# A change to a kernel

A Trainium2 kernel in raw Bass. Each change is traced through the code before it is run; then its result is given, and at the end why.

## The inputs

From the reference program:

~~~python
D_MODEL = 1024
BATCH = 1
SEQ = 256
DEPTH = 1
SSM_WIDTH = D_MODEL // 2
SSM_GROUP = 16
SSM_GROUPS = SSM_WIDTH // SSM_GROUP
SSM_STATE = 64
DT_MIN = 1e-3
DT_MAX = 1e-1
ATTN_HEADS = 8
HEAD_DIM = 64
ATTN_WIDTH = ATTN_HEADS * HEAD_DIM
MOBA_BLOCK = 256
MOBA_TOPK = 3
Q_CHUNK = 64
ROPE_THETA = 500000.0
ROT_DIM = HEAD_DIM // 4
IN_WIDTH = SSM_WIDTH + 3 * ATTN_WIDTH + 2 * D_MODEL
N_EXPERTS = 32
TOP_K = 4
D_FF = D_MODEL
SWIGLU_LIMIT = 7.0
SWIGLU_ALPHA = 1.702
EXPERT_ROWS = 256
RMS_EPS = 1e-5
kernel_name = 'hybrid_s5_moba_moe_block'
_drawn_inputs = setup_inputs
def setup_inputs(seed: int = 0) -> dict:
    key = jax.random.key(seed)
    ks = jax.random.split(key, 32)
    f32 = jnp.float32
    L, D, G, P, C = DEPTH, D_MODEL, SSM_GROUPS, SSM_STATE, SSM_GROUP
    def nrm(k, shape, scale):
        return jax.random.normal(k, shape, f32) * scale
    u01 = jax.random.uniform(ks[8], (L, G), f32)
    return {
        'x': nrm(ks[0], (BATCH, SEQ, D), 1.0),
        'c': nrm(ks[1], (BATCH, D), 1.0),
        'w_ada': nrm(ks[2], (L, D, 6 * D), D ** -0.5),
        'b_ada': nrm(ks[3], (L, 6 * D), 0.01),
        'g_mix': 1.0 + nrm(ks[4], (L, D), 0.01),
        'w_in': nrm(ks[5], (L, D, IN_WIDTH), D ** -0.5),
        'ssm_a_re': -0.5 + nrm(ks[6], (L, G, P), 0.01),
        'ssm_a_im': math.pi * jnp.arange(P, dtype=f32) + nrm(ks[7], (L, G, P), 0.01),
        'ssm_log_dt': math.log(DT_MIN) + u01 * (math.log(DT_MAX) - math.log(DT_MIN)),
        'ssm_b_re': nrm(ks[9], (L, G, P, C), (2 * C) ** -0.5),
        'ssm_b_im': nrm(ks[10], (L, G, P, C), (2 * C) ** -0.5),
        'ssm_c_re': nrm(ks[11], (L, G, C, P), (2 * P) ** -0.5),
        'ssm_c_im': nrm(ks[12], (L, G, C, P), (2 * P) ** -0.5),
        'ssm_d': nrm(ks[13], (L, SSM_WIDTH), 1.0),
        'w_glu': nrm(ks[14], (L, SSM_WIDTH, 2 * D), SSM_WIDTH ** -0.5),
        'w_attn_o': nrm(ks[15], (L, ATTN_WIDTH, D), ATTN_WIDTH ** -0.5),
        'w_out': nrm(ks[16], (L, D, D), D ** -0.5),
        'g_ffn': 1.0 + nrm(ks[17], (L, D), 0.01),
        'w_router': nrm(ks[18], (L, D, N_EXPERTS), D ** -0.5),
        'b_router': nrm(ks[19], (L, N_EXPERTS), 0.01),
        'w_gu': nrm(ks[20], (L, N_EXPERTS, D, 2 * D_FF), D ** -0.5),
        'b_gu': nrm(ks[21], (L, N_EXPERTS, 2 * D_FF), 0.01),
        'w_down': nrm(ks[22], (L, N_EXPERTS, D_FF, D), D_FF ** -0.5),
        'b_down': nrm(ks[23], (L, N_EXPERTS, D), 0.01),
        'g_final': 1.0 + nrm(ks[24], (D,), 0.01),
    }
def setup_inputs(seed=0):
    import zlib
    import numpy as np
    out = dict(_drawn_inputs(seed))
    spreads = {}
    factors = {'g_mix': 6.193,
     'ssm_a_re': 64.0,
     'ssm_log_dt': 20.947,
     'ssm_b_re': 22.472,
     'ssm_b_im': 32.195,
     'ssm_c_re': 25.152,
     'ssm_c_im': 22.018,
     'b_gu': 40.565,
     'b_down': 56.534,
     'g_final': 33.396,
     'ssm_a_im': 5.989,
     'g_ffn': 6.719,
     'b_router': 6.316}
    for name, (base, spread) in spreads.items():
        noise = np.random.default_rng([zlib.crc32(name.encode()), seed]).standard_normal(out[name].shape)
        drawn = base * np.exp(spread * noise) if base else spread * noise
        out[name] = jnp.asarray(drawn.astype(out[name].dtype))
    for name, factor in factors.items():
        out[name] = (out[name] * factor).astype(out[name].dtype)
    return out
~~~

## The kernel

This version passes the check below. Parts that the changes do not touch are left out, as marked.

~~~python
from contextlib import ExitStack
import numpy as np
import concourse.bass as bass
from concourse import mybir
F32 = mybir.dt.float32
I32 = mybir.dt.int32
ALU = mybir.AluOpType
ACT = mybir.ActivationFunctionType
AX = mybir.AxisListType
P = 128
D = 1024
T = 256
TT = T // P
KD = D // P
W = D // 2
KW = W // P
HEADS, HD = 8, 64
G, N, C = 32, 64, 16
ST = G * N // P
EXPERTS, TOPK = 32, 4
CAP = 64
OVER = 15
ITEMS = EXPERTS + OVER
# ... lines 24 to 67 left out
def build(nc, x, c, w_ada, b_ada, g_mix, w_in, a_re, a_im, log_dt, b_re, b_im, c_re, c_im, ssm_d,
# ... lines 69 to 73 left out
    def sem(name):
        return ctx.enter_context(nc.semaphore(name))
    ring = sb("ring", [P, SLOTS, SLOT])
    x_tok = sb("x_tok", [P, TT, D])
    xn_tok = sb("xn_tok", [P, TT, D])
# ... lines 79 to 87 left out
    stat = sb("stat", [P, 4, TT])
# ... lines 89 to 100 left out
    v_tok = cut(TT * W).rearrange("p (i n) -> p i n", i=TT)
# ... lines 102 to 106 left out
    CT = cut(2 * KW * P).rearrange("p (r m n) -> p r m n", r=2, m=KW)
    gates = z.rearrange("p b r n -> p (b r n)")
    gate_mix, gate_ffn = gates[:, 0:D], gates[:, D:D + D // 2]
# ... lines 110 to 121 left out
    mx = sb("mx", [P, 2, 8])
# ... lines 123 to 138 left out
    def stored(k):
        return slice(P * (KW * (k % 2) + k // 2), P * (KW * (k % 2) + k // 2) + P)
# ... lines 141 to 157 left out
    xpart = zone[:, 12288:15360].bitcast(BF16).rearrange("p (c i d) -> p c i d", c=3, i=TT)
    hg = gates[:, 1536:2048].rearrange("p (f s) -> p f s", f=KD)
    modrow = gates[:, 1536:2048]
    ada_sum = {1: merged_at, 2: hT.rearrange("p k t -> p (k t)")}
    late = hT.rearrange("p k t -> p (k t)")
    gate, up, sig, act_ = (late[:, 512 * j:512 * j + 512] for j in range(4))
    squares = tmp.rearrange("p r n -> p (r n)")
    actT = tmp[:, 0, :].rearrange("p (j h s) -> p j h s", j=4, h=2)
    ysb = tmp[:, 1, :]
    pick = ptmp[:, 0:TT * CAP // 2].bitcast(BF16).rearrange("p (i s) -> p i s", i=TT)
    hotb = ptmp[:, CAP:2 * CAP]
    pick32 = ptmp[:, 2 * CAP:3 * CAP]
    wr2 = ptmp[:, 256:512].rearrange("p (k e) -> p k e", k=KD)
    gfin = xn_tok[:, 0, :]
    poswt, pickwT = xn_tok[:, 1, 0:2 * T], xn_tok[:, 1, 2 * T:3 * T]
    brow = cst[:, C_COS:C_COS + D]
    rowT = brow[3 * EXPERTS:P, 0:2 * T].rearrange("p (j t) -> p j t", j=2)
    wr = probs[:, 0:256].rearrange("p (k e) -> p k e", k=KD)
    rt = probs[:, 256:640].rearrange("p (j i e) -> p j i e", j=6, i=TT)
    lg = probs[:, 640:704].rearrange("p (i e) -> p i e", i=TT)
    brt = probs[:, 704:736]
    top = probs[:, 736:752].rearrange("p (i n) -> p i n", i=TT)
    rs = probs[:, 752:760].rearrange("p (i n) -> p i n", i=TT)
    chunk = probs[:, 760:768]
    hot = sb("hot", [P, 3, 48])
    posI = sb("posI", [P, TT, COLS])
    slotI = sb("slotI", [P, COLS])
    itab = sb("itab", [1, 48], I32)
    icnt = sb("icnt", [1, 2], I32)
    ps = ctx.enter_context(nc.psum_tensor("ps", [P, 8, 512], F32))
    arrived = [sem(f"arrived{s}") for s in range(SLOTS)]
    gu_in = [sem(f"gu_in{s}") for s in range(2 * 4)]
# ... lines 190 to 195 stand in the diff
        hD_sb hA_sb proj_sb bu_up scanned xs_set xs_read rot_up rot_read rope_set sc_up negmax expd probs
        probsT_up probsT_sb o_up o_sb mod2_sb row_up row_sb y_skip gelu sig_ga sig_gb sigb_set ya_set
        yb_used merged out_up x1 sq2 xn2 x2T_up h2_sb logit_up top_set ex_set sel_set pos_up pos_sb pos_half rT_up
        rT_sb extra_set cum_up hot_set item_up item_sb hotb_set pick_set hg_up hg_sb gated sig_set
        act_set y_sb pw_up pw_sb pwT_set actT_up actT_sb comb_up comb_add sq3 fin_out
        curve_set angle_set pick_half hg_half up_c gate_s xh_set xr_set xm_set rstd_set
        x_split scale1_set turn turned row_max sqsum2 lnD lnA lnP
        cond_half ada_used Bsum_set mask_set phase_hi scale2_set hgl_up hgl_sb sums_set""".split()
    S = {n: sem(n) for n in names}
    def linker(eng, s):
        count = [0]
        def link(ins):
            count[0] += 1
            ins.then_inc(s, 1)
            eng.wait_ge(s, count[0])
        return link
    def square(eng, link, n, own):
        a, b = ecos[:, own, n // 2:n // 2 + 1], esin[:, own, n // 2:n // 2 + 1]
        c1, s1 = ecos[:, own, n + 1:n + 2], esin[:, own, n + 1:n + 2]
        link(eng.tensor_tensor(c1, a, a, ALU.mult))
        link(eng.tensor_tensor(s1, b, b, ALU.mult))
        link(eng.tensor_tensor(ecos[:, own, n:n + 1], c1, s1, ALU.subtract))
        link(eng.tensor_tensor(c1, a, b, ALU.mult))
        link(eng.tensor_tensor(esin[:, own, n:n + 1], c1, c1, ALU.add))
    def double(eng, link, n, own, scratch):
        w = min(ST // 2, 512 // n)
        for s in range(own.start, own.stop, w):
            shape = [P, w, n - 1]
            cn, sn = (e[:, s:s + w, n:n + 1].to_broadcast(shape) for e in (ecos, esin))
            ct, st = ecos[:, s:s + w, 1:n], esin[:, s:s + w, 1:n]
# ... lines 226 to 232 left out
    LOW, HIGH = slice(0, ST // 2), slice(ST // 2, ST)
    def first_phase(eng, link, own):
        link(eng.memset(ecos[:, own, 0:1], 1.0))
        link(eng.memset(esin[:, own, 0:1], 0.0))
        link(eng.tensor_copy(ecos[:, own, 1:2], sprm[:, 1, own].unsqueeze(2)))
        link(eng.tensor_copy(esin[:, own, 1:2], sprm[:, 2, own].unsqueeze(2)))
    def kp(w):
        return w.rearrange("(k p) n -> p k n", p=P)
    ada, win, glu, wao, wo = kp(w_ada[0]), kp(w_in[0]), kp(w_glu[0]), kp(w_attn_o[0]), kp(w_out[0])
    def several(kind, *numbers):
        return [(kind, n) for n in numbers]
    order = several("first", 0, 1, 2, 3) + several("in", 0, 2) + several("first", 4, 5, 6, 7) + several("in", 1, *range(3, 15))
    order += several("ada", 0, 1, 2) + several("in", 15) + several("ada", 3, 4, 5) + several("ao", 0, 1) + several("ada", 6, 7)
    order += several("glu", 0, 1) + several("ada", 8, 9, 10) + several("glu", 2, 3) + several("ada", *range(11, 16)) + several("out", 0, 1, 2, 3)
    place = {o: n for n, o in enumerate(order)}
    PRE = len(order)
    use_order = several("first", 0, 1, 2, 3) + several("in", 0) + several("first", 4, 5, 6, 7) + several("in", 2, 1, *range(3, 16))
    use_order += several("ao", 0, 1) + several("glu", 0, 1, 2, 3) + several("out", 0, 1, 2, 3)
    done = {o: n + 1 for n, o in enumerate(use_order)}
    USED = len(use_order)
    def source(kind, n):
        if kind == "first":
            half, sc, k4 = n // 4, n % 4 // 2, n % 2
            return ada[:, 4 * k4:4 * k4 + 4, D * sc + W * half:D * sc + W * half + W]
        if kind == "ada":
            return ada[:, n % KD:n % KD + 1, 2 * D * (1 + n // KD):2 * D * (2 + n // KD)]
        if kind == "in":
            return win[:, 4 * (n % 2):4 * (n % 2) + 4, W * (n // 2):W * (n // 2) + W]
        if kind == "ao":
            return wao[:, :, W * n:W * n + W]
        if kind == "glu":
            j = (0, 2, 1, 3)[n]
            return glu[:, :, W * j:W * j + W]
        return wo[:, 2 * n:2 * n + 2, :]
    PROJ_BANK = (0, 2, 0, 2, 0, 0, 0, 4)
    ROT_BANK = (2, 0)
    MOD_BANK = {1: 6, 2: 2}
# ... lines 270 to 276 stand in the diff
        assert n % SLOTS < SLOTS - 1
        return ring[:, n % SLOTS:n % SLOTS + 2, :].rearrange("p s n -> p (s n)")
    gu_slots = [qkov, bcxs, pair(PRE - 12), pair(PRE - 10), ecos_at, merged_yb, pair(PRE - 4), pair(PRE - 2)]
    dn_slots = [pair(PRE - 8), pair(PRE - 6)]
    def gu_slot(par, j):
        return gu_slots[GU_PIECES * par + j].rearrange("p (k n) -> p k n", k=2)
    def dn_slot(j):
        return dn_slots[j].rearrange("p (k n) -> p k n", k=4)
    def slot(n, k):
        return ring[:, n % SLOTS, :].rearrange("p (k n) -> p k n", k=k)
    with nc.Block() as block:
        @block.sync
        def _(sp):
            sp.dma_start(rows[R_C:R_C + KD, :], c.rearrange("a (k p) -> (a k) p", p=P)).then_inc(S["rows_in"], 16)
            sp.dma_start(ident, const[:, C_ID:C_ID + P]).then_inc(S["rows_in"], 16)
            sp.dma_start(x_tok[:, :, :], x[0].rearrange("(i p) d -> p i d", p=P)).then_inc(S["x_in"], 16)
            def wait_free(n):
                if n >= SLOTS:
                    kind, number = order[n - SLOTS]
                    if kind == "ada":
                        sp.wait_ge(S["ada_used"], number + 1)
                    else:
                        sp.wait_ge(w_used, done[kind, number])
            def load_piece(n):
                kind, number = order[n]
                src = source(kind, number)
                wait_free(n)
                sp.dma_start(slot(n, src.shape[1]), src).then_inc(arrived[n % SLOTS], 16)
            def gu_rows(e):
                return w_gu[0, bass.ds(e, 1)].rearrange("e (a p b) n -> p (e a) b n", p=P, b=2)
            def dn_rows(e):
                return w_down[0, bass.ds(e, 1)].rearrange("e (h p q) n -> p (e h) q n", h=2, p=P)
            def load_gu(e, par, j):
                sp.dma_start(gu_slot(par, j), gu_rows(e)[:, j]).then_inc(gu_in[GU_PIECES * par + j], 16)
            def load_dn(e, j):
                sp.dma_start(dn_slot(j), dn_rows(e)[:, j]).then_inc(dn_in[j], 16)
            def half_gu(e, j, b):
                sp.dma_start(gu_slot(e, j)[:, b:b + 1, :], gu_rows(e)[:, j, b:b + 1]).then_inc(gu_in[GU_PIECES * e + j], 16)
            def half_dn(j, b):
                sp.dma_start(dn_slot(j)[:, 2 * b:2 * b + 2, :], dn_rows(0)[:, j, 2 * b:2 * b + 2]).then_inc(dn_in[j], 16)
            for n in range(place["in", 3] + 1):
                load_piece(n)
            sp.dma_start(cst[:, P:], const[:, P:]).then_inc(S["const_in"], 16)
            for r, (b, cc) in enumerate(((b_re, c_re), (b_im, c_im))):
                sp.dma_start(b_in[:, r], b[0].rearrange("(s q) p c -> (q p) s c", q=2)).then_inc(S["const_in"], 16)
                sp.dma_start(c_in[:, r], cc[0].rearrange("(m g) c p -> (g c) m p", m=KW)).then_inc(S["const_in"], 16)
            for n in range(place["in", 3] + 1, place["glu", 0]):
                load_piece(n)
            sp.wait_ge(S["sc_up"], HEADS // 2)
            half_gu(0, 0, 0)
            for n in range(place["glu", 0], place["ada", 8]):
                load_piece(n)
            sp.wait_ge(S["xs_read"], KW)
            half_gu(0, 1, 0), half_gu(0, 1, 1)
            for n in range(place["ada", 8], place["out", 0]):
                load_piece(n)
            sp.wait_ge(w_used, done["ao", 1])
            half_gu(0, 0, 1)
            for n in range(place["out", 0], PRE):
                load_piece(n)
            for j in range(4):
                wait_free(PRE + j)
                half_gu(0, 2 + j // 2, j % 2)
            for j in range(4):
                wait_free(PRE + 4 + j)
                half_dn(j // 2, j % 2)
            sp.wait_ge(S["merged"], 2)
            half_gu(1, 0, 0), half_gu(1, 0, 1), half_gu(1, 1, 1)
            for j in range(4):
# ... lines 346 to 353 stand in the diff
                for j in range(DN_PIECES):
                    sp.wait_ge(w_used, i * PASS + (USED - PASS + GU_PIECES + j + 1))
                    load_dn(e, j)
            with sp.Fori(1, AHEAD) as q:
                next_gu(2 * q, 2 * q, 0)
# ... lines 359 to 365 stand in the diff
                next_gu(2 * q + 1, 2 * q + 1, 1)
            def last_gu(e, j, b, s):
                sp.dma_start(gu_slot(1, j)[:, b:b + 1, :], gu_rows(e)[:, j, b:b + 1]).then_inc(s, 16)
            def last_dn(e, j, b, s):
                sp.dma_start(dn_slot(j)[:, 2 * b:2 * b + 2, :], dn_rows(e)[:, j, 2 * b:2 * b + 2]).then_inc(s, 16)
            z = EXPERTS - 1
            next_dn(z - 2, z - 2)
            next_gu(z - 1, z - 1, 0)
            next_dn(z - 1, z - 1)
            for j in range(GU_PIECES):
                sp.wait_ge(w_used, z * PASS + (USED - 2 * PASS + j + 1))
                if j < GU_PIECES - 1:
                    load_gu(z, 1, j)
                else:
                    last_gu(z, j, 0, gu_in[GU_PIECES + j]), last_gu(z, j, 1, last_gu_in)
            for j in range(DN_PIECES):
                sp.wait_ge(w_used, z * PASS + (USED - PASS + GU_PIECES + j + 1))
                if j < DN_PIECES - 1:
                    load_dn(z, j)
                else:
                    last_dn(z, j, 0, dn_in[j]), last_dn(z, j, 1, last_dn_in)
            sp.wait_ge(S["item_sb"], 5)
            count = sp.value_load(icnt[0:1, 0:1], min_val=EXPERTS, max_val=ITEMS)
            with sp.If(count > EXPERTS):
                with sp.Fori(EXPERTS // 2, (ITEMS + 1) // 2) as q:
                    for par in range(2):
                        with sp.If(2 * q + par < count):
# ... lines 393 to 403 stand in the diff
            mm = nc.tensor.matmul
            def take(kind, number):
                n = place[kind, number]
                pe.wait_ge(arrived[n % SLOTS], 16 * (n // SLOTS + 1))
                return n
            pe.wait_ge(S["rows_in"], 32)
            nc.tensor.transpose(ps[:, 1, 0:KD], rows[0:KD, :], cst[0:KD, C_ID:C_ID + KD]).then_inc(S["cols_up"], 1)
            pe.wait_ge(S["cond_set"], 1)
            def first_products(a):
                half, sc, k4 = a // 4, a % 4 // 2, a % 2
                w = slot(take("first", a), 4)
                for kk in range(4):
                    k = 4 * k4 + kk
                    for j in range(4):
                        last = mm(ps[32 * j:32 * j + 32, 5 + half, P * sc:P * sc + P], condb[:, k, :], w[:, kk, P * j:P * j + P],
                                  start=(k == 0), stop=(k == KD - 1), skip_group_check=True)
                last.then_inc(w_used, 1)
            def first_columns(half):
                pe.wait_ge(S["modrow_sb"], half + 1)
                for cb in range(2):
                    last = nc.tensor.transpose(ps[:, 5 + half, P * cb:P * cb + P], first_row[half][:, P * cb:P * cb + P], ident)
                last.then_inc(S["modT_up"], 1)
            def x_columns(half):
                for k in range(4 * half, 4 * half + 4):
                    for i in range(TT):
                        last = nc.tensor.transpose(xT_bank(k)[:, P * i:P * i + P], xn_tok[:, i, P * k:P * k + P], ident)
                last.then_inc(S["xT_up"], 1)
            first_products(0)
            pe.wait_ge(more_rows_in, 80)
            nc.tensor.transpose(ps[:, 0, 0:R_WIDE], rows[:, :], cst[0:R_WIDE, C_ID:C_ID + R_WIDE])
# ... lines 434 to 439 left out
            pe.wait_ge(S["xn1"], TT)
# ... lines 441 to 448 left out
            def proj(g, h, part=(0, 1, 2, 3), ms=(0, 1, 2, 3)):
# ... lines 450 to 452 left out
                if h == 0 and part[0] == 0:
# ... lines 454 to 468 left out
                for kk in part:
# ... lines 470 to 472 left out
                    if g == 3:
                        for i in range(TT):
# ... lines 475 to 479 left out
                if part[-1] == 3 and ms[-1] == 3:
# ... lines 481 to 553 left out
            def weigh(p):
# ... lines 555 to 557 left out
                for i in range(TT):
# ... lines 559 to 612 left out
            def gate_row(n):
                pe.wait_ge(S["mod2_sb"], n + 1)
                for k in range(KD):
                    t = (GT1, GT2)[n] + k
                    rows, bank = (slice(0, P), 6 + k // 4) if n == 0 else (slice(CAP * (k // 4), CAP * (k // 4) + CAP), 2)
                    own = ps[rows, bank, 2 * P * (k // 2 % 2):2 * P * (k // 2 % 2) + 2 * P].rearrange("p (n b) -> p b n", b=2)[:, k % 2]
                    last = mm(own, mod[:, t:t + 1].to_broadcast([P, rows.stop - rows.start]), ident, start=True, stop=True, skip_group_check=True)
# ... lines 620 to 655 left out
            def gate_up_biases():
                for h in range(2):
                    for b in range(2):
                        own = slice(EXPERTS * b, EXPERTS * b + EXPERTS)
                        mm(ps[CAP * h:CAP * h + CAP, b, :], hotb[own, :], brow[own, 512 * h:512 * h + 512],
                           start=True, stop=False, skip_group_check=True)
            def router_columns(i, ks):
                for k in ks:
                    last = nc.tensor.transpose(x2T_bank(i, k), wide_order(x_tok[:, i, :])[:, k // 2, k % 2, :], ident)
# ... lines 665 to 750 left out
            pe.wait_ge(S["sel_set"], TT)
# ... lines 752 to 760 left out
            def expert_counts():
                for i in range(TT):
                    for a in range(0, P, EXPERTS):
                        last = mm(ps[a:a + EXPERTS, 6, 0:1], sel[:, i, :], ones[:, 0:1],
                                  start=(i == 0), stop=(i == TT - 1), skip_group_check=True)
                last.then_inc(S["pos_up"], 1)
            def gather():
                for f in range(KD):
                    for i in range(TT):
                        for c in range(3):
                            last = mm(ps[:, 2, CAP * f:CAP * f + CAP], xpart[:, c, i, stored(f)], pick[:, i, :],
                                      start=(i == 0 and c == 0), stop=(i == TT - 1 and c == 2), skip_group_check=True)
                last.then_inc(S["hg_up"], 1)
            def further_items():
                own = slice(3 * EXPERTS, P)
                pe.wait_ge(S["pos_sb"], 2)
                for j, src in enumerate((rt[:, 1], rt[:, 2])):
                    for i in range(TT):
                        last = mm(ps[own, 3, T * j + P * i:T * j + P * i + P], src[:, i, :], ident, start=True, stop=True,
# ... lines 780 to 787 left out
            def item_table():
                own = slice(3 * EXPERTS, P)
                pe.wait_ge(S["hot_set"], 1)
                for i in range(TT):
                    for a in (0, CAP):
                        t = P * i + a
                        mm(ps[a:a + CAP, 4, 16 * i:16 * i + OVER], rowT[:, 0, t:t + CAP], hot[own, 0, EXPERTS:ITEMS], start=True, stop=False,
                           skip_group_check=True)
                        mm(ps[a:a + CAP, 4, 16 * i:16 * i + OVER], ones[own, 0:CAP], hot[own, 1, EXPERTS:ITEMS], start=False, stop=True,
                           skip_group_check=True)
                mm(ps[:, 4, 2 * CAP:2 * CAP + OVER], ones[own, :], hot[own, 1, EXPERTS:ITEMS], start=True, stop=True, skip_group_check=True)
# ... lines 799 to 809 left out
            def combine(i, t):
# ... lines 811 to 813 left out
                for h in range(2):
                    pe.wait_ge(S["comb_add"], i * 4 + max(2 * t + h - 1, 0))
                    half = slice(CAP * h, CAP * h + CAP)
                    mm(ps[:, 6 + h, :], pickwT[half, P * t:P * t + P], ysb[half, :], start=True, stop=True).then_inc(S["comb_up"], 1)
            def item(i, par, turn, first=False, last_expert=False):
# ... lines 819 to 824 left out
                for j in range(GU_PIECES):
# ... lines 826 to 831 left out
                    pe.wait_ge(gu_in[GU_PIECES * par + j], turn * 16 + 16)
                    w = gu_slot(par, j)
                    for kk in range(2):
                        if last_expert and j == GU_PIECES - 1 and kk == 1:
                            pe.wait_ge(last_gu_in, 16)
                        for b in range(2):
                            for h in range(2):
                                last = mm(ps[CAP * h:CAP * h + CAP, b, :], hg[:, 2 * j + kk, :],
                                          w[:, kk, D * b + 512 * h:D * b + 512 * h + 512],
                                          start=False, stop=(j == GU_PIECES - 1 and kk == 1), skip_group_check=True)
# ... lines 842 to 846 left out
                if not last_expert:
                    pe.wait_ge(S["pick_set"], i + 2)
                    if first:
                        pe.wait_ge(S["x_split"], TT)
# ... lines 851 to 855 left out
                own = slice(2 * EXPERTS, 3 * EXPERTS)
                for h in range(2):
                    last = mm(ps[CAP * h:CAP * h + CAP, 3, :], hotb[own, :], brow[own, 512 * h:512 * h + 512],
                              start=True, stop=False, skip_group_check=True)
                if first:
                    last.then_inc(S["comb_up"], 2 * TT)
# ... lines 862 to 882 left out
            with pe.Fori(0, EXPERTS // 2 - 1) as q:
# ... lines 884 to 887 left out
            count = pe.value_load(icnt[0:1, 0:1], min_val=EXPERTS, max_val=ITEMS)
            with pe.If(count > EXPERTS):
                pe.wait_ge(S["pick_set"], EXPERTS + 1)
                gather()
                with pe.Fori(EXPERTS // 2, (ITEMS + 1) // 2) as q:
                    for par in range(2):
                        with pe.If(2 * q + par < count):
                            item(2 * q + par, par, q + 1)
            pe.wait_ge(S["y_sb"], count)
            pe.wait_ge(S["pwT_set"], count)
            pe.wait_ge(S["comb_add"], count * 4)
            for t in range(TT):
                for h in range(2):
                    half = slice(CAP * h, CAP * h + CAP)
                    mm(ps[:, LAST_BANK[t] + h, :], pickwT[half, P * t:P * t + P], ysb[half, :], start=True, stop=True).then_inc(S["comb_up"], 1)
        @block.scalar
        def _(act):
# ... lines 905 to 909 left out
            act.dma_start(rows[R_ADA:R_ADA + 2 * KD, :], ada_bias[0:2 * D].rearrange("(k p) -> k p", p=P)).then_inc(more_rows_in, 16)
            act.dma_start(wide_rows[0:4 * KW, :], ada_bias[2 * D:6 * D].rearrange("(k p) -> k p", p=2 * P)).then_inc(more_rows_in, 16)
# ... lines 912 to 922 left out
            nc.scalar.activation(sprow[:, 7, :], sprow[:, 6, :], ACT.Sin, scale=0.5).then_inc(S["curve_set"], 1)
            act.wait_ge(S["x_in"], 16)
            act.wait_ge(S["lnD"], 1)
            for i in range(TT):
                link(nc.scalar.activation(hT[:, 4 * i:4 * i + 4, :].rearrange("p k t -> p (k t)"), x_tok[:, i, :], ACT.Square,
                                          accum_out=stat[:, 0, i:i + 1]))
            nc.scalar.activation(stat[:, 1, :], stat[:, 0, :], ACT.Sqrt, bias=stat[:, 3, 0:1], scale=1.0 / D).then_inc(S["sq1"], 1)
# ... lines 930 to 933 left out
            def first_hidden(half):
# ... lines 935 to 937 left out
                for k in (4 * half + 2, 4 * half + 3):
                    nc.scalar.activation(hT[:, k, :], xT_bank(k), ACT.Identity,
                                         bias=mod[:, SH1 + k:SH1 + k + 1], scale=scale1[:, k:k + 1]).then_inc(S["hA_sb"], 1)
# ... lines 941 to 948 left out
            def head_pair(p):
                act.wait_ge(S["negmax"], p + 1)
                for h in range(2):
                    for j, (a, b) in enumerate(((0, P), (P, 3 * P))):
                        c = 2 * j + h
                        nc.scalar.activation(prob[:, h, a:b], ps[:, 2 + h, a:b], ACT.Exp, bias=mx[:, p % 2, c:c + 1],
                                             scale=HD ** -0.5, accum_out=mx[:, p % 2, 4 + c:5 + c]).then_inc(S["expd"], 1)
                act.wait_ge(S["sums_set"], p + 1)
                for h in range(2):
                    for j, (a, b) in enumerate(((0, P), (P, 3 * P))):
                        c = 4 + 2 * j + h
                        nc.scalar.activation(prob[:, h, a:b], prob[:, h, a:b], ACT.Copy, scale=mx[:, p % 2, c:c + 1]).then_inc(S["probs"], 1)
# ... lines 961 to 967 left out
            for r in range(2):
                for q in range(2):
                    nc.scalar.activation(Cblk[:, r, :, q, :], c_in[:, r], ACT.Copy,
                                         scale=cst[:, C_MC + q:C_MC + q + 1]).then_inc(S[f"Cblk{r}_set"], 1)
            for r in range(2):
                act.wait_ge(S["Bsum_set"], r + 1)
                for q in range(2):
                    nc.scalar.activation(Bblk[:, r, :, q, :], b_sum(r), ACT.Copy,
                                         scale=cst[:, C_MB + q:C_MB + q + 1]).then_inc(S["Bblk_set"], 1)
# ... lines 977 to 979 left out
            for r in range(2):
                act.wait_ge(S[f"CT{r}_up"], 1)
                nc.scalar.activation(CT[:, r].rearrange("p m n -> p (m n)"), ps[:, 4 + 2 * r, :], ACT.Copy,
                                     scale=(1.0 if r == 0 else -1.0)).then_inc(S[f"CT{r}_sb"], 1)
# ... lines 984 to 994 left out
            for j in range(2):
                act.dma_start(brow[EXPERTS * j:EXPERTS * j + EXPERTS, :], b_gu[0, :, D * j:D * j + D]).then_inc(S["late_in"], 16)
# ... lines 997 to 1020 left out
            nc.scalar.activation(squares, x_tok[:, 0, :], ACT.Square, accum_out=stat[:, 0, 0:1]).then_inc(S["sqsum2"], 1)
            act.wait_ge(S["sqsum2"], 1)
            nc.scalar.activation(stat[:, 1, 0:1], stat[:, 0, 0:1], ACT.Sqrt, bias=stat[:, 3, 0:1], scale=1.0 / D).then_inc(S["sq2"], 1)
# ... lines 1024 to 1028 left out
            nc.scalar.activation(halves(xpart[:, 0, 0]), odd_last(x_tok[:, 0, :]), ACT.Copy, scale=stat[:, 2, 0:1]).then_inc(S["xh_set"], 1)
# ... lines 1030 to 1032 left out
            nc.scalar.activation(squares[:, 0:512], x_tok[:, 1, 0:512], ACT.Square, accum_out=mx[:, 0, 0:1]).then_inc(S["sqsum2"], 1)
            act.wait_ge(S["sqsum2"], 2)
            nc.scalar.activation(mx[:, 0, 2:3], mx[:, 0, 0:1], ACT.Identity, bias=stat[:, 3, 0:1], scale=1.0 / D).then_inc(S["sqsum2"], 1)
# ... lines 1036 to 1038 left out
            nc.scalar.activation(squares[:, 512:1024], x_tok[:, 1, 512:1024], ACT.Square, accum_out=mx[:, 0, 1:2]).then_inc(S["sqsum2"], 1)
# ... lines 1040 to 1042 left out
            nc.scalar.activation(stat[:, 1, 1:2], mx[:, 0, 1:2], ACT.Sqrt, bias=mx[:, 0, 2:3], scale=1.0 / D).then_inc(S["sq2"], 1)
            act.wait_ge(S["rstd_set"], 2)
            nc.scalar.activation(halves(xn_tok[:, 1, :]), odd_last(x_tok[:, 1, :]), ACT.Copy, scale=stat[:, 2, 1:2]).then_inc(S["sq2"], 1)
            act.wait_ge(S["sq2"], 3)
            nc.scalar.copy(xpart[:, 0, 1], xn_tok[:, 1, :]).then_inc(S["xh_set"], 1)
            for i in range(TT):
                act.wait_ge(S["top_set"], i + 1)
                nc.scalar.activation(rt[:, 3, i, :], lg[:, i, :], ACT.Exp, bias=rs[:, i, 0:1]).then_inc(S["ex_set"], 1)
            act.wait_ge(S["xr_set"], 2)
            nc.scalar.copy(xpart[:, 1, 1], xn_tok[:, 1, :]).then_inc(S["xm_set"], 1)
            act.wait_ge(S["rT_up"], 1)
            nc.scalar.copy(brow[3 * EXPERTS:P, 0:2 * T], ps[3 * EXPERTS:P, 3, :]).then_inc(S["rT_sb"], 1)
            act.wait_ge(S["x_split"], TT)
            act.dma_start(gfin, g_final.rearrange("(a d) -> a d", a=1).to_broadcast([P, D])).then_inc(S["gfin_in"], 16)
            def item(i, first=False):
                for g in range(2):
                    pair = slice(2 * P * g, 2 * P * g + 2 * P)
                    act.wait_ge(S["gated"], i * 2 + (g + 1))
                    nc.scalar.activation(sig[:, pair], gate[:, pair], ACT.Sigmoid, scale=ALPHA).then_inc(S["sig_set"], 1)
                for j in range(2):
                    act.wait_ge(S["actT_up"], i * 2 + (j + 1))
                    nc.scalar.copy(actT[:, 2 * j:2 * j + 2].rearrange("p j h s -> p (j h s)"),
                                   ps[:, j, 0:T]).then_inc(S["actT_sb"], 1)
                act.wait_ge(S["pw_up"], i + 1)
                if first:
                    act.wait_ge(S["x_split"], TT)
                else:
                    act.wait_ge(S["pwT_set"], i)
                nc.scalar.copy(poswt, ps[:, 5, :]).then_inc(S["pw_sb"], 1)
            item(0, first=True)
            with act.Fori(1, EXPERTS) as i:
                item(i)
            act.wait_ge(S["item_sb"], 5)
            count = act.value_load(icnt[0:1, 0:1], min_val=EXPERTS, max_val=ITEMS)
            with act.If(count > EXPERTS):
                with act.Fori(EXPERTS, ITEMS) as i:
                    with act.If(i < count):
                        item(i)
# ... lines 1081 to 1096 stand in the diff
            link = linker(pool, S["lnP"])
            pool.wait_ge(S["sprm_sb"], 1)
            first_phase(nc.gpsimd, link, HIGH)
            for n in (2, 4, 8, 16, 32):
                square(nc.gpsimd, link, n, HIGH)
                double(nc.gpsimd, link, n, HIGH, (xs[:, 0, 0], xs[:, 0, 1]))
            square(nc.gpsimd, link, T // 4, HIGH)
            double(nc.gpsimd, link, T // 4, HIGH, (xs[:, 0, 0], xs[:, 0, 1]))
            square(nc.gpsimd, link, T // 2, HIGH)
            pool.wait_ge(S["phases"], 1)
            double(nc.gpsimd, link, T // 2, HIGH, (xs[:, 0, 0], xs[:, 0, 1]))
            pool.engine_nop().then_inc(S["phase_hi"], 1)
            pool.wait_ge(S["const_in"], 80)
            pool.wait_ge(w_used, done["first", 7])
            nc.gpsimd.tensor_copy(identb, ident).then_inc(S["mask_set"], 1)
            nc.gpsimd.tensor_copy(maskb, cst[:, C_CAUSAL:C_CAUSAL + P]).then_inc(S["mask_set"], 1)
            for j in range(8):
                b = j % 2
                zr, zi = z[:, b, 0, :].rearrange("p (s t) -> p s t", s=2), z[:, b, 1, :].rearrange("p (s t) -> p s t", s=2)
                cs, sn = ecos[:, 2 * j:2 * j + 2, :], esin[:, 2 * j:2 * j + 2, :]
                xr, xi = xs[:, b, 0, :].rearrange("p (s t) -> p s t", s=2), xs[:, b, 1, :].rearrange("p (s t) -> p s t", s=2)
                t = ptmp[:, :].rearrange("p (s t) -> p s t", s=2)
                pool.wait_ge(S["scanned"], 4 * j + 4)
                if j >= 2:
                    pool.wait_ge(S["xs_read"], j // 2)
                link(nc.gpsimd.tensor_tensor(xr, zr, cs, ALU.mult))
                link(nc.gpsimd.tensor_tensor(t, zi, sn, ALU.mult))
                link(nc.gpsimd.tensor_tensor(xr, xr, t, ALU.subtract))
                link(nc.gpsimd.tensor_tensor(xi, zr, sn, ALU.mult))
                link(nc.gpsimd.tensor_tensor(t, zi, cs, ALU.mult))
# ... lines 1127 to 1129 left out
        def _(dve):
            link = linker(dve, S["lnD"])
            V = nc.vector
            link(V.memset(stat[:, 3, :], EPS))
# ... lines 1134 to 1164 left out
            for part in parts + [rest]:
                link(V.scalar_tensor_tensor(row(6), row(8), -float(part), row(6), ALU.mult, ALU.add))
# ... lines 1167 to 1176 left out
            link(V.reciprocal(row(10), row(10)))
            dve.wait_ge(S["sq1"], 1)
            link(V.reciprocal(stat[:, 2, :], stat[:, 1, :]))
            for i in range(TT):
                V.tensor_scalar(xn_tok[:, i, :], x_tok[:, i, :], stat[:, 2, i:i + 1], None, ALU.mult).then_inc(S["xn1"], 1)
# ... lines 1182 to 1194 left out
            def first_modulation(half):
# ... lines 1196 to 1199 left out
                k4 = slice(4 * half, 4 * half + 4)
# ... lines 1201 to 1229 left out
            def rotary(n):
# ... lines 1231 to 1233 left out
                for b in range(2):
                    t = tmp[:, b, :].rearrange("p (m t) -> p m t", m=2)
                    own = dst[:, 2 * b:2 * b + 2, :]
# ... lines 1237 to 1242 left out
                    link(V.tensor_tensor(own, own, cos, ALU.mult))
                    last = V.tensor_tensor(own, own, t, ALU.add)
# ... lines 1245 to 1276 left out
            def largest(p):
                b = p % 2
                dve.wait_ge(S["sc_up"], p + 1)
                V.tensor_reduce(mx[:, b, 0:2], ps[:, 2:4, 0:P], AX.X, ALU.max).then_inc(S["row_max"], 1)
                V.tensor_reduce(mx[:, b, 2:4], ps[:, 2:4, P:3 * P], AX.X, ALU.max).then_inc(S["row_max"], 1)
                dve.wait_ge(S["row_max"], 2 * p + 2)
                V.tensor_scalar(mx[:, b, 0:4], mx[:, b, 0:4], -HD ** -0.5, None, ALU.mult).then_inc(S["negmax"], 1)
            def inverse_sums(p):
                b = p % 2
                dve.wait_ge(S["expd"], 4 * p + 4)
                V.reciprocal(mx[:, b, 4:8], mx[:, b, 4:8]).then_inc(S["sums_set"], 1)
# ... lines 1288 to 1331 left out
            def merge(h):
                m4 = slice(4 * h, 4 * h + 4)
# ... lines 1334 to 1361 left out
            def add_rows_of(i, n, width, banks):
                part = slice(n, n + width)
                scr = xn_tok[:, i, part]
                link(V.tensor_tensor(scr, banks, gate_mix[:, part], ALU.mult))
                V.tensor_tensor(x_tok[:, i, part], x_tok[:, i, part], scr, ALU.add).then_inc(S["x1"], 1)
            def inverse(i):
                dve.wait_ge(S["sq2"], i + 1)
                V.reciprocal(stat[:, 2, i:i + 1], stat[:, 1, i:i + 1]).then_inc(S["rstd_set"], 1)
                dve.wait_ge(S["rstd_set"], i + 1)
            sel, pos, wgt, ex, eq, run = (rt[:, j] for j in range(6))
            def chosen(i):
                dve.wait_ge(S["logit_up"], i + 2)
                link(V.scalar_tensor_tensor(lg[:, i, :], ps[:, 5 + i, 0:EXPERTS], stat[:, 2, i:i + 1], brt[:, :], ALU.mult, ALU.add))
# ... lines 1375 to 1395 left out
            add_rows_of(0, 0, D, ps[:, 4:6, :].rearrange("p b n -> p (b n)"))
# ... lines 1397 to 1406 left out
            V.scalar_tensor_tensor(halves(xn_tok[:, 0, :]), odd_last(x_tok[:, 0, :]), stat[:, 2, 0:1], halves(xpart[:, 0, 0]),
# ... lines 1408 to 1420 left out
            for i in range(TT):
                V.tensor_scalar(rs[:, i, 0:1], top[:, i, 0:1], -1.0, None, ALU.mult).then_inc(S["top_set"], 1)
            link(V.tensor_copy(pos, posI[:, :, 0:EXPERTS]))
            def first_modulated(half):
                f4 = slice(4 * half, 4 * half + 4)
# ... lines 1426 to 1438 left out
            def choose(col):
                for t in range(TT):
                    last = V.tensor_scalar(pick[:, t, :], slots, posI[:, t, bass.ds(col, 1)], None, ALU.is_equal)
                    last.then_inc(S["pick_half" if t == 0 else "pick_set"], 1)
            for i in range(TT):
# ... lines 1444 to 1446 left out
                link(V.reciprocal(rs[:, i, 2:3], rs[:, i, 2:3]))
# ... lines 1448 to 1479 left out
            def scaled_rows(i):
                dve.wait_ge(w_used, i * PASS + USED)
                V.tensor_tensor(ysb, ps[:, 3, :], gate_ffn, ALU.mult).then_inc(S["y_sb"], 1)
            def add_rows(i, t, bank=6):
                for h in range(2):
                    dve.wait_ge(S["comb_up"], i * 4 + (2 * t + h + 1))
                    V.tensor_tensor(x_tok[:, t, 512 * h:512 * h + 512], x_tok[:, t, 512 * h:512 * h + 512], ps[:, bank + h, :],
                                    ALU.add).then_inc(S["comb_add"], 1)
            def item(i, first=False, last_expert=False):
                dve.wait_ge(S["hg_up"], i + 1)
                choose(i + 1)
                if not first:
                    weights_of(i - 1, i)
                    scaled_rows(i)
                    dve.wait_ge(S["comb_add"], i * 4)
                    add_rows(i, 0)
                dve.wait_ge(w_used, i * PASS + (USED + GU_PIECES))
                pair = [slice(2 * P * g, 2 * P * g + 2 * P) for g in range(2)]
# ... lines 1498 to 1503 left out
                    dve.wait_ge(S["gate_s"], i * 2 + (g + 1))
                    dve.wait_ge(S["up_c"], i * 2 + (g + 1))
                    V.scalar_tensor_tensor(act_[:, pair[g]], up[:, pair[g]], 1.0, gate[:, pair[g]], ALU.add, ALU.mult).then_inc(S["act_set"], 1)
                if first:
                    dve.engine_nop().then_inc(S["comb_add"], 2 * TT)
                else:
                    add_rows(i, 1)
                if not last_expert:
                    modulated(i + 2)
                dve.wait_ge(S["actT_up"], i * 2 + 2)
                expert_of(i + 1)
            item(0, first=True)
            dve.wait_ge(S["item_up"], 1)
            V.tensor_copy(posI[:, :, EXPERTS:ITEMS], ps[:, 4, 0:TT * 16].rearrange("p (i n) -> p i n", i=TT)[:, :, 0:OVER]).then_inc(S["item_sb"], 1)
            V.tensor_copy(slotI[:, 0:EXPERTS], cst[:, C_SL:C_SL + 1].to_broadcast([P, EXPERTS])).then_inc(S["item_sb"], 1)
            V.tensor_scalar(slotI[:, EXPERTS:ITEMS], ps[:, 4, 2 * CAP:2 * CAP + OVER], -1.0, cst[:, C_SL:C_SL + 1], ALU.mult, ALU.add).then_inc(S["item_sb"], 1)
            V.tensor_copy(itab[:, 0:ITEMS], ps[0:1, 6, 8:8 + ITEMS]).then_inc(S["item_sb"], 1)
            V.tensor_scalar(icnt[:, 0:1], ps[0:1, 6, 2:3], float(EXPERTS), None, ALU.add).then_inc(S["item_sb"], 1)
            dve.wait_ge(S["item_sb"], 5)
            with dve.Fori(1, EXPERTS - 1) as i:
                item(i)
            item(EXPERTS - 1, last_expert=True)
            count = dve.value_load(icnt[0:1, 0:1], min_val=EXPERTS, max_val=ITEMS)
            with dve.If(count > EXPERTS):
                modulated(EXPERTS + 1)
                with dve.Fori(EXPERTS, ITEMS) as i:
                    with dve.If(i < count):
                        item(i)
            weights_of(count - 1, count)
            scaled_rows(count)
# ... lines 1534 to 1545 stand in the diff
        "w_down", "b_down", "g_final"]
def kernel(**inputs):
    from concourse import bacc
    from concourse.bass_utils import run_bass_kernel_spmd
    nc = bacc.Bacc("TRN2", target_bir_lowering=False, num_devices=1, dynamic_dma_scratch_size=1024)
    arrays = {f"in_{n}": np.ascontiguousarray(inputs[n]) for n in _INS}
    arrays["in_const"] = constants()
    args = [nc.dram_tensor(n, a.shape, F32, kind="ExternalInput").ap() for n, a in arrays.items()]
    out = nc.dram_tensor("out_0", (1, T, D), F32, kind="ExternalOutput").ap()
    build(nc, *args, out)
    r = run_bass_kernel_spmd(nc, [arrays], core_ids=[0])
    return r.results[0]["out_0"]
~~~

## The check

Each version is built for the chip and then run in the instruction-level simulator with its race detector on. The run must end, and the outputs must be finite and agree with the reference within bounds. A version can fail by a data race, a semaphore race, a deadlock, NaN or inf, wrong values, a read of memory that it has not written, or a refusal by the build. The simulator fills memory that was never written with NaN and refuses most reads of bytes that still belong to an earlier tile. The race detector takes semaphore waits and drains, with what follows from them, as order. Queue order serves between TensorE's matmuls and transposes, except in the row-tile case below; on another engine it does not order a compute instruction's write after an earlier compute instruction's read, whatever the distance. It also counts as data races, when nothing orders them, two engines on one PSUM bank and 32-partition quadrant, reads included; two matmuls from different row tiles of one tiling mode into one bank and quadrant; and two Pool instructions in which different Q7 cores both read or both write the same 16 partitions, the cores being counted from each operand's start partition. A wait on an engine's compute instruction covers its earlier compute instructions. Most reads of SBUF or PSUM bytes last written under another tensor's name are refused, padding included.

## Change 1, to the kernel above

~~~diff
--- before.py
+++ after.py
@@ -190,6 +190,7 @@
     dn_in = [sem(f"dn_in{s}") for s in range(2)]
     w_used = sem("w_used")
     last_gu_in, last_dn_in, x_sums = sem("last_gu_in"), sem("last_dn_in"), sem("x_sums")
+    last_scaled, last_out = sem("last_scaled"), sem("last_out")
     more_rows_in, more_cols_up = sem("more_rows_in"), sem("more_cols_up")
     names = """x_in const_in rows_in ssm_in late_in gfin_in out_stored ones_set cols_up cols_sb cond_set ssm_rows sprm_up sprm_sb Bblk_set Cblk0_set
         Cblk1_set BT_up CT0_up CT1_up BT_sb CT0_sb CT1_sb phases modrow_sb modT_up mod1_sb sq1 xn1 xT_up
@@ -270,7 +271,7 @@
     LAST_BANK = (6, 0)
     GU_PIECES, DN_PIECES = 4, 2
     PASS = GU_PIECES + DN_PIECES
-    AHEAD = 8
+    AHEAD, HALF_AHEAD = 6, 8
     def held(n):
         return ring[:, n % SLOTS, :]
     def pair(n):
@@ -346,8 +347,8 @@
                 wait_free(PRE + 8 + j)
                 half_gu(1, 2 + j // 2, j % 2)
             half_gu(1, 1, 0)
-            def next_gu(i, e, par):
-                for j in range(GU_PIECES):
+            def next_gu(i, e, par, part=range(GU_PIECES)):
+                for j in part:
                     sp.wait_ge(w_used, i * PASS + (USED - 2 * PASS + j + 1))
                     load_gu(e, par, j)
             def next_dn(i, e):
@@ -359,7 +360,14 @@
                 next_dn(2 * q - 1, 2 * q - 1)
                 next_gu(2 * q + 1, 2 * q + 1, 1)
                 next_dn(2 * q, 2 * q)
-            with sp.Fori(AHEAD, EXPERTS // 2 - 1) as q:
+            with sp.Fori(AHEAD, HALF_AHEAD) as q:
+                next_gu(2 * q, 2 * q, 0, (0, 1))
+                next_dn(2 * q - 1, 2 * q - 1)
+                next_gu(2 * q, 2 * q, 0, (2, 3))
+                next_gu(2 * q + 1, 2 * q + 1, 1, (0, 1))
+                next_dn(2 * q, 2 * q)
+                next_gu(2 * q + 1, 2 * q + 1, 1, (2, 3))
+            with sp.Fori(HALF_AHEAD, EXPERTS // 2 - 1) as q:
                 next_dn(2 * q - 1, 2 * q - 1)
                 next_gu(2 * q, 2 * q, 0)
                 next_dn(2 * q, 2 * q)
@@ -393,11 +401,10 @@
                             e = sp.value_load(itab[0:1, bass.ds(2 * q + par, 1)], min_val=0, max_val=EXPERTS - 1)
                             next_gu(2 * q + par, e, par)
                             next_dn(2 * q + par, e)
-            for i in range(TT):
-                for h in range(2):
-                    own = slice(W * h, W * h + W)
-                    sp.wait_ge(S["fin_out"], 2 * i + h + 1)
-                    sp.dma_start(out[0, P * i:P * i + P, own], x_tok[:, i, own]).then_inc(S["out_stored"], 16)
+            for i, h in ((0, 0), (0, 1), (1, 0)):
+                own = slice(W * h, W * h + W)
+                sp.wait_ge(S["fin_out"], 2 * i + h + 1)
+                sp.dma_start(out[0, P * i:P * i + P, own], x_tok[:, i, own]).then_inc(S["out_stored"], 16)
             sp.wait_ge(S["out_stored"], 32 * TT)
         @block.tensor
         def _(pe):
@@ -1081,16 +1088,14 @@
             nc.scalar.activation(stat[:, 1, :], stat[:, 3, :], ACT.Sqrt).then_inc(S["sq3"], 1)
             act.wait_ge(S["sq3"], 1)
             for i in range(TT):
-                for h in range(2):
-                    act.wait_ge(S["comb_add"], count * 4 + (2 * i + h + 1))
-                    own = slice(W * h, W * h + W)
-                    nc.scalar.activation(late[:, D * i + W * h:D * i + W * h + W], x_tok[:, i, own], ACT.Square,
-                                         accum_out=mx[:, i, h:h + 1]).then_inc(x_sums, 1)
-                    act.wait_ge(x_sums, 3 * i + 2 * h + 1)
-                    if h == 0:
-                        nc.scalar.activation(mx[:, i, 2:3], mx[:, i, 0:1], ACT.Identity, bias=stat[:, 3, 0:1], scale=1.0 / D).then_inc(x_sums, 1)
-                        act.wait_ge(x_sums, 3 * i + 2)
-                nc.scalar.activation(stat[:, 1, i:i + 1], mx[:, i, 1:2], ACT.Sqrt, bias=mx[:, i, 2:3], scale=1.0 / D).then_inc(S["sq3"], 1)
+                act.wait_ge(S["comb_add"], count * 4 + (2 * i + 2))
+                nc.scalar.activation(late[:, D * i:D * i + D], x_tok[:, i, :], ACT.Square, accum_out=mx[:, i, 0:1]).then_inc(x_sums, 1)
+                act.wait_ge(x_sums, i + 1)
+                nc.scalar.activation(stat[:, 1, i:i + 1], mx[:, i, 0:1], ACT.Sqrt, bias=stat[:, 3, 0:1], scale=1.0 / D).then_inc(S["sq3"], 1)
+            act.wait_ge(last_scaled, 2)
+            nc.scalar.activation(x_tok[:, 1, W:D], ysb, ACT.Copy, scale=stat[:, 2, 1:2]).then_inc(last_out, 1)
+            act.wait_ge(last_out, 1)
+            act.dma_start(out[0, P:T, W:D], x_tok[:, 1, W:D]).then_inc(S["out_stored"], 16)
         @block.gpsimd
         def _(pool):
             nc.gpsimd.memset(ones[:, :], 1.0).then_inc(S["ones_set"], 1)
@@ -1534,12 +1539,17 @@
             dve.wait_ge(S["comb_add"], count * 4)
             add_rows(count, 0, LAST_BANK[0]), add_rows(count, 1, LAST_BANK[1])
             dve.wait_ge(S["gfin_in"], 16)
-            for i in range(TT):
-                dve.wait_ge(S["sq3"], i + 2)
-                link(V.reciprocal(stat[:, 2, i:i + 1], stat[:, 1, i:i + 1]))
-                for h in range(2):
-                    own = slice(W * h, W * h + W)
-                    V.scalar_tensor_tensor(x_tok[:, i, own], x_tok[:, i, own], stat[:, 2, i:i + 1], gfin[:, own], ALU.mult, ALU.mult).then_inc(S["fin_out"], 1)
+            dve.wait_ge(S["comb_add"], count * 4 + 4)
+            V.tensor_tensor(ysb, x_tok[:, 1, W:D], gfin[:, W:D], ALU.mult).then_inc(last_scaled, 1)
+            dve.wait_ge(S["sq3"], 2)
+            link(V.reciprocal(stat[:, 2, 0:1], stat[:, 1, 0:1]))
+            for h in range(2):
+                own = slice(W * h, W * h + W)
+                V.scalar_tensor_tensor(x_tok[:, 0, own], x_tok[:, 0, own], stat[:, 2, 0:1], gfin[:, own], ALU.mult, ALU.mult).then_inc(S["fin_out"], 1)
+            dve.wait_ge(S["sq3"], 3)
+            V.reciprocal(stat[:, 2, 1:2], stat[:, 1, 1:2]).then_inc(last_scaled, 1)
+            dve.wait_ge(last_scaled, 2)
+            V.scalar_tensor_tensor(x_tok[:, 1, 0:W], x_tok[:, 1, 0:W], stat[:, 2, 1:2], gfin[:, 0:W], ALU.mult, ALU.mult).then_inc(S["fin_out"], 1)
     ctx.close()
 _INS = ["x", "c", "w_ada", "b_ada", "g_mix", "w_in", "ssm_a_re", "ssm_a_im", "ssm_log_dt", "ssm_b_re", "ssm_b_im",
         "ssm_c_re", "ssm_c_im", "ssm_d", "w_glu", "w_attn_o", "w_out", "g_ffn", "w_router", "b_router", "w_gu", "b_gu",
~~~

### Trace

1. Hunks in order.
 - Two semaphores added: `last_scaled`, `last_out`.
 - `AHEAD` goes 8 to 6, with `HALF_AHEAD = 8`.
 - `next_gu` gains `part`.
 - A new sp loop covers q = 6, 7 with split gate/up loads (`gu_slots`, `dn_slots`, `gu_in`, `dn_in`, `w_used`). The later loop starts at 8.
 - sp stores three output quarters instead of four.
 - ScalarE squares a whole 1024-wide row block into `late` and `mx[:, i, 0:1]`, then scales `ysb` into `x_tok[:, 1, W:D]` and stores it.
 - VectorE forms `ysb` early, then scales three quarters of `x_tok`.

2. Coverage of the expert loads. The first loop now ends at q = 5 with gu10, dn9, gu11, dn10. At q = 6: gu12 pieces 0,1; dn11; gu12 pieces 2,3; gu13 pieces 0,1; dn12; gu13 pieces 2,3. At q = 7: the same for gu14, dn13, gu15, dn14. At q = 8: dn15, gu16, dn16, gu17. At q = 14: dn27, gu28, dn28, gu29. The tail is dn29, gu30, dn30, gu31, dn31. Every item and piece appears once, with matching parity (12 and 14 at 0, 13 and 15 at 1).

3. Can the split order deadlock? `next_gu(12)` piece j waits for `12*6 + USED - 12 + j + 1` = USED+60+j+1, which is item 10's piece j used. `next_dn(11)` waits for USED+60+4+j+1, item 10's down piece j used. Item 10 needs gu10 and dn10, both issued at q = 5. The waits read USED+61, 62, 65, 66, and then USED+63, 64, already met. Next gu13 pieces 0,1 wait for USED+67, 68. Item 11 has gu11 from q = 5 and dn11 just issued, so it can run. dn12 waits for USED+71, 72, item 11's down pieces, which need nothing unissued. gu13 pieces 2,3 wait for USED+69, 70, already met. At q = 7 item 12 has all its gu pieces and dn12. At q = 8 dn15 waits on item 14, whose gu14 and dn14 are issued. No cycle.

4. Could a slot be overwritten early or a load semaphore be met by the wrong load? Each piece keeps its own `w_used` threshold, since j comes from `part` and not from a position in it. A load starts only after PE used the previous contents, and PE had waited for the full count on that `gu_in`. In these loops two loads therefore never share a semaphore in flight. As the Trainium skill's DMA page says, only the full 16 per transfer means that the data landed, and those counts are unchanged.

5. ScalarE sums. `comb_add` is waited at count*4+2 and then at count*4+4. `add_rows` increments once per half, t = 0 first, so each wait covers both halves of row block i. `late[:, D*i:D*i+D]` spans 0:1024 and 1024:2048, which is exactly the 2048 columns that the old four writes covered. Could gate, up or act data still be in use there? The last `comb_add` increments follow `comb_up`, which PE gives after the final item's down products and therefore after the transposes of `act_`.

6. `x_sums` counts 1, 2 and is waited at i+1 = 1, 2. The Sqrt computes sqrt(sum/D + EPS), with `stat[:, 3, 0:1]` as bias, so the value matches the former two-step sum. The first Sqrt over both `stat[:, 1, :]` columns is waited through `sq3 >= 1`. `sq3` then goes to 2 and 3, the values that VectorE waits for.

7. The new `ysb` write. `ysb = tmp[:, 1, :]` is 512 wide because `squares` flattens tmp to the 1024 columns of a row block, and the product is 512 wide. Does PE still read `ysb`? VectorE waits `comb_add >= count*4+4`. The last such increment is on an add that waited for `comb_up` at count*4+4, the last final matmul. PE completes matmuls in program order, so all four readers are done. `actT` is in `tmp[:, 0, :]`, disjoint. The older VectorE write of `ysb` lies before `y_sb`, which PE waited for.

8. Inputs of that product. The same wait covers VectorE's own writes to `x_tok[:, 1, W:D]`, a needed wait since the skill's VectorE page says that the pipeline drain does not make a same-engine read-after-write safe. `gfin` is `xn_tok[:, 0, :]`, and `gfin_in >= 16` stands before the read. ScalarE may read `x_tok[:, 1, :]` for Square at the same time, a harmless pair of SBUF reads.

9. Row block 0. `sq3 >= 2` comes after the Square of `x_tok[:, 0, :]` and the Sqrt into `stat[:, 1, 0:1]`. The reciprocal is linked through `lnD`. The two scale instructions then overwrite `x_tok[:, 0, own]` in place and raise `fin_out` to 1 and 2. ScalarE's Square of block 1 touches neither these bytes nor `stat[:, 2, 0:1]`.

10. Row block 1, VectorE side. `sq3 >= 3` follows Square and Sqrt for i = 1. The reciprocal raises `last_scaled` to 2, VectorE waits for 2, then scales `x_tok[:, 1, 0:W]` and raises `fin_out` to 3. The ScalarE Square had finished reading these columns.

11. Row block 1, ScalarE side. `last_scaled >= 2` needs both VectorE increments, so `ysb` and `stat[:, 2, 1:2]` are both written and VectorE's read of `x_tok[:, 1, W:D]` is over. Does ScalarE's write race its own Square's read? `x_sums >= 2` was waited before the Sqrt, which closes it. The concurrent VectorE write is in columns 0:W and the ScalarE write in W:D, disjoint. The product x·g·rstd is the same, only with the factors in another order.

12. Operand legality. Copy with a `[P, 1]` scale occurs already with `stat[:, 2, 0:1]`; both operands are fp32 SBUF and 512 wide. The Trainium skill's DMA page counts ScalarE among the HWDGE issuers. `last_out >= 1` orders the write before the DMA, whose source [128, 512] matches `out[0, P:T, W:D]`.

13. Output completion. sp waits `fin_out` at 1, 2, 3 for (0,0), (0,1), (1,0). Four DMAs add 64 to `out_stored`, and `32 * TT` is 64. The single wait is for the total, so it does not depend on which DMA arrives first. The four destination quarters are disjoint.

14. Semaphores: the names list holds about 124, and the listed extras about 18 plus SLOTS. Two more stay below the 256 on the core, of which some are reserved; SLOTS is in an unseen line but sizes a ring of big buffers.

15. The riskiest new access is the reuse of `ysb` while PE could still read it, closed by `dve.wait_ge(S["comb_add"], count * 4 + 4)`. Next is ScalarE's overwrite of `x_tok[:, 1, W:D]`, closed by `act.wait_ge(last_scaled, 2)`. The reordered loads keep their thresholds and form no cycle. The forecast is a pass.

Verdict before the run: it passes the check (chance of passing: 93 in 100).

### Result

The version passed the check. It also gave the right result on a Trainium2 chip.

## Why change 1 passed

A near version failed with a data race:

~~~text
RaceCondition: Single-core race (core 0)
READ(x_tok) without proper synchronization with prior op WRITE(x_tok) which is DVE instruction #955, but this READ is only synchronized with DVE instructions through #951.
Prior Instruction I-4253 : DVE TensorTensor wait:S[comb_up]>=R[DVE_tmp_4250] out=[dt.float32@x_tok_set+1536:[[2048, 128], [1, 512]]] in=[dt.float32@x_tok_set+1536:[[2048, 128], [1, 512]], dt.float32@ps_set+512:[[4096, 128], [1, 512]]] op=AluOpType.add  update:S[comb_add]++1
[cut]
~~~

From that version to this one:

~~~diff
--- before.py
+++ after.py
@@ -1540,4 +1540,5 @@
             add_rows(count, 0, LAST_BANK[0]), add_rows(count, 1, LAST_BANK[1])
             dve.wait_ge(S["gfin_in"], 16)
+            dve.wait_ge(S["comb_add"], count * 4 + 4)
             V.tensor_tensor(ysb, x_tok[:, 1, W:D], gfin[:, W:D], ALU.mult).then_inc(last_scaled, 1)
             dve.wait_ge(S["sq3"], 2)
~~~

The place easiest to break is the new early product on VectorE. `V.tensor_tensor(ysb, x_tok[:, 1, W:D], gfin[:, W:D], ALU.mult)` reads columns that the same engine has just written in the last `add_rows`. The line that keeps it right is `dve.wait_ge(S["comb_add"], count * 4 + 4)`.

The near version lacks only that line. Its message names a VectorE `TensorTensor` that writes `x_tok_set+1536` and raises `comb_add`. Offset 1536 is 1024 + 512, so these are the bytes of `x_tok[:, 1, W:D]`. The input `ps_set+512` is bank 1, the second half of `LAST_BANK[1] = 0`. The reader is cut off, but it must be the `ysb` product: ScalarE waits for the same `comb_add` count before its Square of that block, and the repair adds only a VectorE wait right before the product.

In the near version only the wait on `gfin_in` stands between the two, and it tells nothing about the add. The message counts the read as ordered only through #951, while the write is #955. The Trainium skill's VectorE page states the rule: the drain between two VectorE instructions does not make a same-engine read-after-write safe.

On ScalarE, `act.wait_ge(last_scaled, 2)` then holds back the overwrite of `x_tok[:, 1, W:D]` until the product has read it and the reciprocal is written.

The trace in hindsight. The deciding step is 8, which calls the `comb_add` wait needed for VectorE's own writes to `x_tok[:, 1, W:D]` and cites the right rule; the near version's message confirms it. Step 15 puts the reuse of `ysb` first instead. That reuse would be held back even without the new line, because the VectorE queue had already waited for `comb_up` at count*4+4 before the last add, and that covers the four final matmuls. The recounted thresholds USED+61 to USED+72, the 124 names, and the total of 64 on `out_stored` hold. The 18 further semaphores of step 14 already include the two new ones, so its "two more" counts them twice, without effect on the limit. Step 5 leans on left-out lines for the transposes of `act_`. The passing run settles the load order in the simulator, and the chip run gave the right result.

To carry over. When a change makes VectorE read a tile sooner after its own last write, check for a wait on the semaphore that this very write raises; a wait on another semaphore between the two instructions does not order them unless its increment itself follows from that write.
